# A change to a kernel

A Trainium2 kernel in Tile for eight cores. Each change is traced through the code before it is run; then its result is given, and at the end why.

## The inputs

From the reference program:

~~~python
D_MODEL = 1024
BATCH = 1
SEQ = 2048
DEPTH = 1
CHUNK = 64
WINDOW = 128
WINDOW_CHUNKS = WINDOW // CHUNK
N_Q_HEADS = 8
N_KV_HEADS = 2
Q_PER_KV = N_Q_HEADS // N_KV_HEADS
HEAD_DIM = 64
ATTN_WIDTH = N_Q_HEADS * HEAD_DIM
KV_WIDTH = N_KV_HEADS * HEAD_DIM
SSM_WIDTH = D_MODEL // 2
SSM_GROUP = 16
SSM_GROUPS = SSM_WIDTH // SSM_GROUP
SSM_STATE = 64
DT_MIN = 1e-3
DT_MAX = 1e-1
N_BRANCHES = 2
IN_WIDTH = ATTN_WIDTH + 2 * KV_WIDTH + SSM_WIDTH + N_BRANCHES * D_MODEL
D_FF = 2816
CONV_WIDTH = 3
REL_BUCKETS = 32
REL_MAX_DIST = 128
RMS_EPS = 1e-6
NEG_INF = -1e30
kernel_name = "hybrid_swa_sink_s5_convffn_block"
~~~

The reference program's inputs, by name, type and shape, before any split over the cores:

~~~text
x: bfloat16 [1, 2048, 1024]
w_in: bfloat16 [1, 1024, 3328]
attn_sinks: bfloat16 [1, 8]
w_attn_branch: bfloat16 [1, 512, 1024]
lam_re: bfloat16 [1, 32, 64]
lam_im: bfloat16 [1, 32, 64]
log_dt: bfloat16 [1, 32]
ssm_b_re: bfloat16 [1, 32, 64, 16]
ssm_b_im: bfloat16 [1, 32, 64, 16]
ssm_c_re: bfloat16 [1, 32, 16, 64]
ssm_c_im: bfloat16 [1, 32, 16, 64]
ssm_d: bfloat16 [1, 512]
w_glu: bfloat16 [1, 512, 512]
b_glu: bfloat16 [1, 512]
w_ssm_branch: bfloat16 [1, 512, 1024]
w_out: bfloat16 [1, 1024, 1024]
rel_bias: bfloat16 [32, 8]
norm_mix: bfloat16 [1, 1024]
norm_ffn: bfloat16 [1, 1024]
w_up: bfloat16 [1, 1024, 5632]
conv_w: bfloat16 [1, 3, 5632]
conv_b: bfloat16 [1, 5632]
w_down: bfloat16 [1, 2816, 1024]
norm_final: bfloat16 [1024]
~~~

## The kernel

This version passes the check below. Parts that the changes do not touch are left out, as marked.

~~~python
import math
import ml_dtypes
import numpy as np
import concourse.bass as bass
from concourse import mybir
from concourse import replica_groups as rgp
from concourse.libnrt import CoreAddress
ALL = ("core_a", "core_b", "hbm")
BF = mybir.dt.bfloat16
F32 = mybir.dt.float32
ALU = mybir.AluOpType
ACT = mybir.ActivationFunctionType
AX = mybir.AxisListType
ET = mybir.EngineType
D = 1024
KT = 8
TOK = 256
DFF = 2816
FT = 22
EPS = 1e-6
NEG = -1e30
T = 8
NCH = 256
GROUP = [list(range(8))]
def input_shard_spec():
    return {
        "x": (None, ALL, None),
        "lam_re": (None, ALL, None),
        "lam_im": (None, ALL, None),
        "log_dt": (None, ALL),
        "ssm_b_re": (None, ALL, None, None),
        "ssm_b_im": (None, ALL, None, None),
        "ssm_c_re": (None, ALL, None, None),
        "ssm_c_im": (None, ALL, None, None),
        "ssm_d": (None, ALL),
    }
def _t5_bucket(rel):
    nb, max_exact = 16, 8
    bucket = (rel > 0).astype(np.int32) * nb
    n = np.abs(rel)
    large = max_exact + (
        np.log(np.maximum(n, 1) / max_exact) / np.log(128 / max_exact) * (nb - max_exact)
    ).astype(np.int32)
    large = np.minimum(large, nb - 1)
    return bucket + np.where(n < max_exact, n, large)
def _bc(ap, axis, n):
    a = ap.unsqueeze(axis)
    shape = list(a.shape)
    shape[axis] = n
    return a.broadcast_to(shape)
def kernel(tc, ins, outs):
    nc = tc.nc
    out = outs[0]
    A = {k: ins[k][tuple(slice(None) for _ in ins[k].shape)] for k in ins}
# ... lines 55 to 68 left out
    bias_dram = nc.dram_tensor("bias_scratch", [64, 8, 320], BF)
    from contextlib import ExitStack
    with ExitStack() as es:
# ... lines 72 to 78 left out
        def sb(name, shape, dt=F32):
            return cp.tile(shape, dt, name=name)
        def mb(name, shape, dt=F32):
            return mp.tile(shape, dt, name=name)
        def pst(shape, dt=F32, name="pt"):
            return ps.tile(shape, dt, name=name, tag="ps")
        def wk(shape, dt=F32, tag="wk", bufs=2):
            return cur[0].tile(shape, dt, name=tag, tag=tag, bufs=bufs)
        man = es.enter_context(ExitStack())
        man.enter_context(tc.manual_schedule(engines={ET.PE, ET.DVE, ET.Activation, ET.SP, ET.Pool}))
        NP = 9
# ... lines 90 to 99 left out
        nc.scalar.dma_start(out=ident, in_=ident_t[:, :])
        nc.sync.dma_start(out=x_sb[:, 0, :], in_=xv[:, 0, :])
        nc.sync.dma_start(out=x_sb[:, 1, :], in_=xv[:, 1, :])
        nc.scalar.dma_start(out=vec_n[:], in_=A["norm_mix"].rearrange("o (k p) -> (o k) p", p=128))
        ldv = A["log_dt"][0:1, :].rearrange("o (a b) -> o b a", b=2)
# ... lines 105 to 138 left out
        def wchunk(view, pool=None, **kw):
            w = (pool or wp).tile([128, 2048], BF, name="w", **(kw or dict(tag="w")))
            k = view.shape[1]
            nc.sync.dma_start(out=w[:].rearrange("p (k n) -> p k n", k=k), in_=view)
            return w[:].rearrange("p (k n) -> p k n", k=k)
        win_v = A["w_in"][0].rearrange("(k p) n -> p k n", p=128)
        def win_chunk(c):
            return wchunk(win_v[:, :, c * 256 : (c + 1) * 256])
# ... lines 147 to 149 left out
        w_u = [win_chunk(3)]
        nc.sync.dma_start(out=lam_re[:], in_=A["lam_re"][0].rearrange("(a b) p -> (b p) a", b=2))
        nc.sync.dma_start(out=lam_im[:], in_=A["lam_im"][0].rearrange("(a b) p -> (b p) a", b=2))
        w_u.append(win_chunk(4))
        w_q0 = wchunk(win_v[:, 0:4, 0:512])
        nc.sync.dma_start(out=br[:], in_=A["ssm_b_re"][0].rearrange("(a b) p c -> (b p) a c", b=2))
        nc.sync.dma_start(out=bi[:], in_=A["ssm_b_im"][0].rearrange("(a b) p c -> (b p) a c", b=2))
        c2 = mb("c2", [64, 2, 2, 64], BF)
        for j, nm in enumerate(("ssm_c_re", "ssm_c_im")):
            v = A[nm][0].rearrange("g c p -> (g c) p")
            for dup in range(2):
                nc.sync.dma_start(out=c2[:, j, dup, :], in_=v)
        w_q = [w_q0, wchunk(win_v[:, 4:8, 0:512])]
        w_g = [win_chunk(5)]
        dsk = mb("dsk", [64, 1], BF)
        nc.sync.dma_start(out=dsk[:], in_=A["ssm_d"].rearrange("o c -> c o"))
        w_g.append(win_chunk(6))
        sink_b = mb("sink_b", [128, 8], BF)
        nc.sync.dma_start(out=sink_b[:], in_=A["attn_sinks"][0:1, :].broadcast_to([128, 8]))
        nc.sync.dma_start(out=vec_m[0:8, :], in_=A["norm_ffn"].rearrange("o (k p) -> (o k) p", p=128))
        nc.sync.dma_start(out=vec_m[8:12, :], in_=A["b_glu"].rearrange("o (k p) -> (o k) p", p=128))
        cv_n = sb("cv_n", [44, 4, 128], BF)
        nc.sync.dma_start(out=cv_n[:, 0:3, :], in_=A["conv_w"][0].rearrange("j (k p) -> k j p", p=128))
        nc.sync.dma_start(out=cv_n[:, 3, :], in_=A["conv_b"].rearrange("o (k p) -> (o k) p", p=128))
        def rstd_of(ss, ss_b, name):
            r = sb(name, [128, 1])
            dve.tensor_scalar(r[:], ss, ss_b, D * EPS, ALU.add, ALU.add)
            pool_e.tensor_tensor(r[:], r[:], mhalf[:], ALU.pow)
            return r
        wz = pst([128, 512])
        def pe_warm(n):
            for _ in range(n):
                pe.matmul(wz[:], zz[:, 0:128], zz[:], start=True, stop=True)
# ... lines 183 to 202 left out
        TWO_PI = 6.283185
        MAGIC = 12582912.0
# ... lines 205 to 207 left out
        xg = wk([128, KT * TOK], F32, "xg", 1)[:].rearrange("p (k t) -> p k t", k=KT)
        def x_hi(eng, k):
            src = xps[k // 4][:, k % 4, :]
            if eng is act:
                act.activation(xh[:, k, :], src, ACT.Copy, scale=gmix[:, k : k + 1])
            else:
                dve.tensor_scalar(xh[:, k, :], src, gmix[:, k : k + 1], None, ALU.mult)
        for k in range(4, 8):
# ... lines 216 to 228 left out
        KO = (4, 0, 5, 1, 6, 2, 7, 3)
        K4 = (4, 5, 6, 7, 0, 1, 2, 3)
        def k_mm(lo, ks, first, last):
            for k in ks:
                pe.matmul(k_ps[:], w_kv[:, k, 0:128], (xh, xl)[lo][:, k, :], start=first == (lo, k), stop=last == (lo, k))
        k_mm(0, KO[:5], (0, 4), None)
        for t in range(2):
# ... lines 236 to 246 left out
        def x_g(k):
            act.activation(xg[:, k, :], xps[k // 4][:, k % 4, :], ACT.Copy, scale=gmix[:, k : k + 1])
        def x_lo(k):
            pool_e.tensor_tensor(xl[:, k, :], xg[:, k, :], xh[:, k, :], ALU.subtract)
        def h_t(eng, k):
            eng.tensor_tensor(hT[:, k, :], xg[:, k, :], rrow[:], ALU.mult)
        for k in K4:
            x_g(k)
# ... lines 255 to 265 left out
        def u_mm(c):
            ups.extend(pst([128, TOK]) for _ in range(2))
            for k in (KO, K4)[c]:
                for m in (2 * c, 2 * c + 1):
                    pe.matmul(
                        ups[m][:], w_u[c][:, k, (m % 2) * 128 : (m % 2) * 128 + 128], (xh, hT)[c][:, k, :],
                        start=k == 4, stop=k == 3,
                    )
        def u_out(m):
            for hf in range(2):
                H = slice(64 * hf, 64 * hf + 64)
                src = ups[m][H, :].rearrange("p (c j s) -> p s j c", j=4, s=2)
                rsc = rrow[H, :].rearrange("p (c j s) -> p s j c", j=4, s=2)
                for s_ in range(2):
                    dst = u_send[64 * (1 - s_) : 64 * (1 - s_) + 64, 2 * m + hf]
                    if m < 2:
                        dve.tensor_tensor(dst, src[:, s_], rsc[:, s_], ALU.mult)
                    else:
                        act.activation(dst, src[:, s_], ACT.Copy)
        u_mm(0)
        bp = pst([8, 320])
# ... lines 287 to 347 left out
        ES, EC = rot[:, 0], rot[:, 1]
        tick = mb("tick", [1, 16], BF)
        nc.sync.dma_start(out=tick[:, 0:8], in_=u_send[0:1, 7, 3, 0:8])
        k_recv = mb("k_recv", [128, 8, 128], BF)
        v_recv = mb("v_recv", [64, 8, 128], BF)
        coll = ExitStack()
        cc = coll.enter_context(
            tc.collective(replica_groups=GROUP, shared_outs=[u_recv[:], k_recv[:], v_recv[:]], sems=2)
        )
        s_u, s_kv = cc.sems
        inc_u = cc.remote_dma_broadcast_einops(
            u_recv[:].rearrange("p r s c -> p r (s c)"),
            u_send.rearrange("p r s c -> p r (s c)"),
# ... lines 361 to 379 left out
        for ri in range(2):
            ctp = pst([128, 64], BF)
            pe.transpose(ctp[:], c2[:, ri].rearrange("p a b -> p (a b)"), ident[0:64, 0:64])
            for b in range(2):
                P = slice(64 * b, 64 * b + 64)
# ... lines 385 to 388 left out
        def q_mm(m):
            p = pst([128, TOK])
            for j in range(2 * KT):
                k = j % KT
                src = (xh, xl)[j // KT]
                lw = w_qp[:, k, m].rearrange("p kv d -> p (kv d)")
                pe.matmul(p[:], lw, src[:, k, :], start=j == 0, stop=j == 2 * KT - 1)
            return p
        def q_out(m, p):
            qf = wk([128, TOK], F32, "qf", 4)
            dve.scalar_tensor_tensor(qf[:], p[:], 0.125, rrow[:], ALU.mult, ALU.mult)
            act.activation(qT[:, 0, m, :], qf[:], ACT.Copy)
            return qf
        def q_lo(m, qf):
            pool_e.tensor_tensor(qT[:, 1, m, :], qf[:], qT[:, 0, m, :], ALU.subtract)
# ... lines 404 to 409 left out
        def att_mm(t):
            lg = [pst([128, 4, 128]) for _ in range(2)]
            lgs[t] = lg
            for m in range(4):
                for n, (qi, ki) in enumerate(((0, 0), (1, 0), (0, 1))):
                    for c in range(2):
                        for kv in range(2):
                            R = slice(64 * kv, 64 * kv + 64)
# ... lines 418 to 422 left out
        def att_max(t):
            ls = wk([128, KT * TOK], F32, "xg", 1)[:, 0:1024] if t == 0 else wk([128, 1024], F32, "ls1", 1)[:]
            ls = ls.rearrange("p (h k) -> p h k", h=8)
            lg = lgs[t]
# ... lines 427 to 437 left out
        def att_exp(t, hs):
            pb, ls = pbs[t]
            for h_ in hs:
                act.activation(
                    pb[:, h_, :], ls[:, h_, :], ACT.Exp, bias=mx[:, t, h_ : h_ + 1],
                    accum_out=sm[:, t, h_ : h_ + 1],
                )
            if 7 in hs:
                act.activation(esk[:, t, :], esk[:, t, :], ACT.Exp)
        def att_norm(t):
            pb = pbs[t][0]
            dve.tensor_tensor(sm[:, t, :], sm[:, t, :], esk[:, t, :], ALU.add)
            dve.tensor_scalar(sm[:, t, :], sm[:, t, :], 0.5, None, ALU.mult)
            dve.reciprocal(sm[:, t, :], sm[:, t, :])
            for h_ in range(8):
                dve.tensor_scalar(pb[:, h_, :], pb[:, h_, :], sm[:, t, h_ : h_ + 1], None, ALU.mult)
        def att_tr(t):
            pb = pbs[t][0]
            p1 = pst([128, 8, 128], BF)
            for h_ in range(8):
                pe.transpose(p1[:, h_, :], pb[:, h_, :], ident)
            pt1 = wk([128, 8, 128], BF, "pt1", 2)
            dve.tensor_copy(pt1[:], p1[:])
            return pt1
        def att_out(t, pt1):
            o = pst([128, 4, 128])
            for kv in range(2):
                C = slice(64 * kv, 64 * kv + 64)
                for c in range(2):
                    for m in range(4):
                        pe.matmul(
                            o[C, m, 64 * c : 64 * c + 64], v_sb[:, 2 * t + c, C],
                            pt1[:, 4 * kv + m, 64 * c : 64 * c + 64], start=True, stop=True,
                        )
            dve.tensor_copy(attnT[:, :, t * 128 : (t + 1) * 128], o[:])
        gates = mb("gates", [128, 16, TOK], BF)
        def gate(m):
            p = pst([128, TOK])
            w = w_g[m // 2]
            for k in range(KT):
                pe.matmul(p[:], w[:, k, (m % 2) * 128 : (m % 2) * 128 + 128], hT[:, k, :], start=k == 0, stop=k == KT - 1)
            act.activation(gates[:, m, :], p[:], ACT.Tanh, scale=0.5)
# ... lines 480 to 500 left out
        def fill():
            if fills:
                fills.pop(0)()
# ... lines 504 to 549 left out
        qps = [q_mm(m) for m in range(3)]
        inc_kv = cc.remote_dma_broadcast_einops(
            k_recv[:], k_send[:].rearrange("p a b -> p (a b)"), remote_sem=s_kv, repeat="R p f -> S p R f"
        )
        inc_kv += cc.remote_dma_broadcast_einops(
            v_recv[:], v_send[:], remote_sem=s_kv, repeat="R p f -> S p R f"
        )
        nc.sync.dma_start(out=tick[:, 8:16], in_=k_send[0:1, 1, 0:8])
        w_g += [win_chunk(8 + i) for i in range(-1, 5)]
        def rows_chunks(name, n_rows):
            v = A[name][0].rearrange("(k p) n -> p k n", p=128)
            return [wchunk(v[:, 2 * i : 2 * i + 2, :]) for i in range(n_rows // 256)]
        wab_v = A["w_attn_branch"][0].rearrange("(kv m d) n -> kv d m n", kv=2, d=64)
        w_ab = []
        for i in range(2):
            w = wp.tile([128, 2048], BF, name="w", tag="w")
            wv = w[:].rearrange("p (k n) -> p k n", k=2)
            for kv in range(2):
                nc.sync.dma_start(out=wv[64 * kv : 64 * kv + 64], in_=wab_v[kv][:, 2 * i : 2 * i + 2, :])
            w_ab.append(wv)
        w_glu = wchunk(A["w_glu"][0].rearrange("(k p) n -> p k n", p=128))
# ... lines 571 to 573 left out
        pool_e.tensor_scalar(npi[:], pw[:, 1], -1.0, None, ALU.mult)
        cc.wait_inc(s_u, inc_u, acquire=[u_recv[:]])
        cc.wait_inc(s_kv, inc_kv, acquire=[k_recv[:], v_recv[:]])
        coll.close()
        bb = mb("bb", [128, 2, 2, 16])
# ... lines 579 to 587 left out
        def gx_mid():
            qfs.append(q_out(0, qps[0]))
        def cprod(eng, o, pre, pim, vre, vim, write, tag, mid=None):
            for ri, (a0, b0, a1, b1) in enumerate(((pre, vre, pim, vim), (pre, vim, pim, vre))):
                if ri == 1 and mid:
                    mid()
                q0 = wk(o, F32, tag + "0", 1)
                q1 = wk(o, F32, tag + "1", 1)
                for a in range(2):
                    eng.tensor_tensor(q0[:, a], a0[a], b0[a], ALU.mult)
                    eng.tensor_tensor(q1[:, a], a1[a], b1[a], ALU.mult)
                for a in range(2):
                    for b in range(2):
                        P = slice(64 * b, 64 * b + 64)
                        dst = write(ri, a, b)
                        if ri == 0:
                            eng.tensor_tensor(dst, q0[P, a], q1[P, a], ALU.subtract)
                        else:
                            eng.tensor_tensor(dst, q0[P, a], q1[P, a], ALU.add)
        cprod(
            dve,
# ... lines 609 to 620 left out
        for ri in range(2):
            for a in range(2):
# ... lines 623 to 625 left out
                if ri == 0:
                    dve.tensor_copy(wst[:, ri, a], tp[:])
                else:
                    act.activation(wst[:, ri, a], tp[:], ACT.Copy)
        hmask = mb("hmask", [64, 1])
# ... lines 631 to 639 left out
        def q_mid():
            for m in range(3):
                q_lo(m, qfs[m])
# ... lines 643 to 720 left out
        dve.scalar_tensor_tensor(lall[0:64, 1, :], ident[0:64, 0:64], dskf[:], lp[:, 0:64], ALU.mult, ALU.add)
        dve.scalar_tensor_tensor(lall[64:128, 0, :], ident[0:64, 0:64], dskf[:], lp[:, 0:64], ALU.mult, ALU.add)
        dve.tensor_tensor(tmp[:], gr[:], EC, ALU.mult)
        dve.tensor_tensor(tmp2[:], gi[:], ES, ALU.mult)
        dve.tensor_tensor(hst[:, 0, :, 1:], tmp[:], tmp2[:], ALU.subtract)
        dve.tensor_tensor(hst[:, 1, :, 1:], wr[:], wi[:], ALU.add)
        att_norm(0)
        y_send = wk([128, 1024], BF, "xsend", 1)[:].rearrange("p (r c t) -> p r c t", r=8, c=32)
        y_recv = mb("y_recv", [128, 8, 32, 4], BF)
        ysv = y_send.rearrange("p r c t -> p (r c) t")
        for tau in range(4):
            p = pst([128, NCH])
            for j in range(tau + 1):
                d_ = tau - j
                pe.matmul(
                    p[:], lall[:, 2 * d_ : 2 * d_ + 2, :].rearrange("p l c -> p (l c)"), u_recv[:, :, j, :],
                    start=j == 0, stop=False,
                )
            for a in range(2):
                for ri in range(2):
                    pe.matmul(
                        p[:],
                        ca[:, ri, a, 2 * tau + 1 : 2 * tau + 3, :].rearrange("p l c -> p (l c)"),
                        hst[:, ri, a, 0:NCH],
                        start=False,
                        stop=a == 1 and ri == 1,
                    )
            act.activation(ysv[:, :, tau], p[:], ACT.Gelu_apprx_tanh)
        with tc.collective(replica_groups=GROUP, shared_outs=[y_recv[:]], sems=1) as cc:
            (s,) = cc.sems
            inc = cc.remote_dma_broadcast_einops(
                y_recv[:].rearrange("p r c t -> p r (c t)"),
                y_send.rearrange("p r c t -> p r (c t)"),
                remote_sem=s, rearrange="R p S f -> S p R f",
            )
            pt_0 = att_tr(0)
            att_norm(1)
            gate(12)
            att_out(0, pt_0)
            gate(13)
            pt_1 = att_tr(1)
            gate(14)
            att_out(1, pt_1)
            gate(15)
            cc.wait_inc(s, inc, acquire=[y_recv[:]])
        m1 = mb("m1", [128, 8, TOK], BF)
        def ab(m):
            p = pst([128, TOK])
            for k in range(4):
                pe.matmul(p[:], w_ab[k // 2][:, k % 2, m * 128 : (m + 1) * 128], attnT[:, k, :], start=k == 0, stop=k == 3)
            dve.scalar_tensor_tensor(m1[:, m, :], gates[:, m, :], 1.0, p[:], ALU.add, ALU.mult)
        for m in range(4):
            ab(m)
        y2 = mb("y2", [128, 4, TOK], BF)
        yrv = y_recv[:].rearrange("p (a b) c t -> p b a (c t)", b=2)
        y2v = y2[:].rearrange("p a (f q) -> p q a f", q=2)
        for b in range(2):
            for q in range(2):
                o, i = y2v[64 * b : 64 * b + 64, q], yrv[64 * q : 64 * q + 64, b]
                if b == 0:
                    dve.tensor_copy(o, i)
                else:
                    act.activation(o, i, ACT.Copy)
        ab(4)
        ab(5)
        yb = mb("yb", [128, 4, TOK], BF)
        for m in range(4):
            p = pst([128, TOK])
            for k in range(4):
                pe.matmul(p[:], w_glu[:, k, m * 128 : (m + 1) * 128], y2[:, k, :], start=k == 0, stop=k == 3)
            tg = wk([128, TOK], BF, "tg", 2)
            act.activation(tg[:], p[:], ACT.Tanh, scale=0.5, bias=bgh[:, m : m + 1])
            dve.scalar_tensor_tensor(yb[:, m, :], tg[:], 1.0, y2[:, m, :], ALU.add, ALU.mult)
        ab(6)
        ab(7)
        mixT = wk([128, KT, TOK], BF, "a4", 1)
        for m in range(8):
            p = pst([128, TOK])
            for k in range(4):
                pe.matmul(p[:], w_sb[k // 2][:, k % 2, m * 128 : (m + 1) * 128], yb[:, k, :], start=k == 0, stop=k == 3)
            m2 = wk([128, TOK], BF, "m2", 2)
            dve.scalar_tensor_tensor(m2[:], gates[:, 8 + m, :], 1.0, p[:], ALU.add, ALU.mult)
            dve.tensor_tensor(mixT[:, m, :], m1[:, m, :], m2[:], ALU.add)
        x2 = sb("x2", [128, 2, D])
        h2T = sb("h2T", [128, KT, TOK + 2], BF)
        hal_s = sb("hal_s", [16, D], BF)
        h2s = {}
        ss2 = mb("ss2", [128, 4])
        dve.memset(ss2[:], 0.0)
        def out_mm(t, hf, p=None, ks=range(KT)):
            S = slice(hf * 512, (hf + 1) * 512)
            if p is None:
                p = pst([128, 512])
            for k in ks:
                pe.matmul(
                    p[:], mixT[:, k, t * 128 : (t + 1) * 128], w_o[k // 2][:, k % 2, S],
                    start=k == 0, stop=k == KT - 1,
                )
            return p
        def out_x2(t, hf, p):
            S = slice(hf * 512, (hf + 1) * 512)
            dve.scalar_tensor_tensor(x2[:, t, S], p[:], 0.25, x_sb[:, t, S], ALU.mult, ALU.add)
            jn = wk([128, D], BF, f"junk{t}", 1)
            act.activation(jn[:, 0:512], x2[:, t, S], ACT.Square, accum_out=ss2[:, 2 * t + hf : 2 * t + hf + 1])
        def out_norm(t):
            r = rstd_of(ss2[:, 2 * t : 2 * t + 1], ss2[:, 2 * t + 1 : 2 * t + 2], f"rs2{t}")
            h2 = wk([128, D], BF, "h", 2)
            h2s[t] = h2
            act.activation(h2[:, 512:], x2[:, t, 512:], ACT.Copy, scale=r[:])
            dve.tensor_scalar(h2[:, 0:512], x2[:, t, 0:512], r[:], None, ALU.mult)
        def h2_tr(t):
            for hf in range(2):
                tp = pst([128, 4, 128], BF)
                for k in range(4):
                    kk_ = 4 * hf + k
                    pe.transpose(tp[:, k, :], h2s[t][:, kk_ * 128 : (kk_ + 1) * 128], ident)
                c = slice(2 + t * 128, 2 + (t + 1) * 128)
                if hf == 0:
                    for k in (0, 2):
                        dve.tensor_tensor(h2T[:, k : k + 2, c], tp[:, k : k + 2, :], _bc(vecs[:, k : k + 2], 2, 128), ALU.mult)
                else:
                    for k in range(4):
                        act.activation(h2T[:, 4 + k, c], tp[:, k, :], ACT.Copy, scale=vecs[:, 4 + k : 5 + k])
        for hf in range(2):
            out_x2(1, hf, out_mm(1, hf))
        out_norm(1)
        with tc.collective(replica_groups=GROUP, shared_outs=[hal_s[:]], sems=1) as cc:
            (s,) = cc.sems
            inc = cc.remote_dma_broadcast_einops(
                hal_s[:], h2s[1][126:128, :], remote_sem=s, repeat="R p f -> S (R p) f"
            )
            op = [out_mm(0, 0), out_mm(0, 1, ks=range(5))]
            out_x2(0, 0, op[0])
            h2_tr(1)
            out_mm(0, 1, op[1], range(5, KT))
            out_x2(0, 1, op[1])
            out_norm(0)
            cc.wait_inc(s, inc, acquire=[hal_s[:]])
        mixer.close()
        fp = es.enter_context(tc.sbuf_pool(name="fp", bufs=1, reuse_waits="tile"))
        cur[0] = es.enter_context(tc.sbuf_pool(name="fk", bufs=2, reuse_waits="tile"))
        wup_v = A["w_up"][0].rearrange("(k p) n -> p k n", p=128)
        wdn_v = A["w_down"][0].rearrange("(k p) n -> p k n", p=128)
        nfin = fp.tile([128, D], BF, name="nfin")
        w_up, w_dn = [], []
        for c in range(11):
            wv = wchunk(wup_v[:, :, c * 256 : (c + 1) * 256])
            wg = wchunk(wup_v[:, :, DFF + c * 256 : DFF + (c + 1) * 256])
            w_up.append((wv, wg))
            if c == 1:
                nc.sync.dma_start(out=nfin[:], in_=A["norm_final"].unsqueeze(0).broadcast_to([128, D]))
            if c > 1:
                w_dn.append(wchunk(wdn_v[:, 2 * c - 4 : 2 * c - 2, :], fp, tag=f"wd{c - 2}"))
        for c in (9, 10):
            w_dn.append(wchunk(wdn_v[:, 2 * c : 2 * c + 2, :], fp, tag=f"wd{c}"))
        gT = fp.tile([128, FT, TOK], BF, name="gT")
        def up_mm(p, i, side, c0, c1):
            w = w_up[i // 2][side]
            for k in range(KT):
                pe.matmul(
                    p[:, c0:c1], w[:, k, (i % 2) * 128 : (i % 2) * 128 + 128], h2T[:, k, c0:c1],
                    start=k == 0, stop=k == KT - 1,
                )
        ups = {}
        early = [(i // 2, i % 2) for i in range(6)]
        def early_mm(e):
            ups[e] = pst([128, TOK + 2])
            up_mm(ups[e], *e, 130, TOK + 2)
        for e in early[:5]:
            early_mm(e)
        hp_ = pst([128, KT, 2])
        for k in range(KT):
            pe.matmul(hp_[:, k, :], hal_s[:, k * 128 : (k + 1) * 128], ptab_s[0:16, 0:2], start=True, stop=True)
        dve.tensor_tensor(h2T[:, :, 0:2], hp_[:], _bc(vecs[:, 0:8], 2, 2), ALU.mult)
        h2_tr(0)
        early_mm(early[5])
        pend = []
        def flush():
            if pend:
                i, val, gt = pend.pop()
                gg = wk([128, TOK], BF, "gg", 3)
                act.activation(gg[:], gt[:], ACT.Gelu_apprx_tanh)
                pool_e.tensor_tensor(gT[:, i, :], gg[:], val[:], ALU.mult)
        o_recv = fp.tile([128, 8, D], BF, name="o_recv")
        groups = ((128, 64), (192, 32), (224, 32))
        o_h = [fp.tile([128, 8 * n], BF, name=f"o_h{g}") for g, (_, n) in enumerate(groups)]
        o_rech = [fp.tile([64, 8, D], BF, name=f"o_rech{g}") for g in range(2)]
        nf32 = fp.tile([128, D], BF, name="nf32")
        x2s, nfs, both, fold = [], {}, {}, []
        for g, (t0, n) in enumerate(groups):
            x2s.append(fp.tile([128, 8 * n], F32, name=f"x2s{g}"))
            fold += [(g, h) for h in range(128 // n)]
            if n not in nfs:
                nfs[n] = fp.tile([128, 8 * n], BF, name=f"nfs{n}")
                both[n] = fp.tile([128, 128], F32, name=f"both{n}")
                pool_e.tensor_tensor(both[n][:, 0:n], ident[:, 0:n], ident[:, n : 2 * n], ALU.add)
                for h in range(2, 128 // n):
                    pool_e.tensor_tensor(both[n][:, 0:n], both[n][:, 0:n], ident[:, h * n : h * n + n], ALU.add)
                for h in range(1, 128 // n):
                    pool_e.tensor_copy(both[n][:, h * n : h * n + n], both[n][:, 0:n])
        zero_d = [rec[:, r_, :] for rec in (o_recv, o_rech[0]) for r_ in range(1, 8)]
        zero_p = [o_rech[1][:, r_, c : c + 512] for r_ in range(1, 8) for c in (0, 512)]
        for i in range(FT):
            pp = []
            for side in range(2):
                if (i, side) in ups:
                    p = ups[(i, side)]
                    up_mm(p, i, side, 0, 130)
                else:
                    p = pst([128, TOK + 2])
                    up_mm(p, i, side, 0, TOK + 2)
                pp.append(p)
            a1, a2, a3 = [], [], []
            for side in range(2):
                f = i + side * FT
                a1.append(wk([128, TOK], F32, f"a1{side}", 3))
                act.activation(a1[side][:], pp[side][:, 2:], ACT.Identity, scale=cv[:, 2, f : f + 1], bias=cv[:, 3, f : f + 1])
            flush()
            for side in range(2):
                f = i + side * FT
                a2.append(wk([128, TOK], F32, f"a2{side}", 2))
                dve.scalar_tensor_tensor(a2[side][:], pp[side][:, 1 : TOK + 1], cv[:, 1, f : f + 1], a1[side][:], ALU.mult, ALU.add)
            for side in range(2):
                f = i + side * FT
                a3.append(wk([128, TOK], BF if side == 0 else F32, f"a3{side}", 3))
                dve.scalar_tensor_tensor(a3[side][:], pp[side][:, 0:TOK], cv[:, 0, f : f + 1], a2[side][:], ALU.mult, ALU.add)
            pend.append((i, a3[0], a3[1]))
            if i > 3 and fold:
                g, h = fold.pop(0)
                t0, n = groups[g]
                act.activation(
                    x2s[g][n * h : n * h + n, :], x2[t0 - 128 : t0 - 128 + n, 1, 8 * n * h : 8 * n * (h + 1)], ACT.Copy
                )
            if i == 16:
                pool_e.tensor_scalar(nf32[:], nfin[:], 32.0, None, ALU.mult)
                for n in nfs:
                    for h in range(128 // n):
                        pool_e.tensor_copy(nfs[n][n * h : n * h + n, :], nf32[n * h : n * h + n, 8 * n * h : 8 * n * (h + 1)])
            if i > 1 and zero_d:
                dve.memset(zero_d.pop(0), 0.0)
                pool_e.memset(zero_p.pop(0), 0.0)
        flush()
        ov = out[0].rearrange("(r t p) d -> t p r d", t=2, p=128)[0]
        og = [out[0].rearrange("(r q) f -> q r f", q=TOK)[t0 : t0 + n] for t0, n in groups]
        coll = ExitStack()
        recs = [o_recv[:], o_rech[0][:], o_rech[1][0:32], o_rech[1][32:64]]
        cc = coll.enter_context(tc.collective(replica_groups=GROUP, shared_outs=recs, sems=8))
        batches = (((1, 3), (3, 8)), ((1, 3), (3, 8)), ((1, 8),), ((1, 3), (3, 6), (6, 8)))
        sem_of = {}
        for n, bs in enumerate(batches):
            for b in bs:
                for r_ in range(*b):
                    sem_of[n, r_] = cc.sems[sum(len(x) for x in batches[:n]) + bs.index(b)]
        def gather(n):
            rec = recs[n]
            if n == 0:
                moves = [(rec[:, 0, :], lambda r_: rec[:, r_, :])]
            else:
                m = groups[n - 1][1]
                moves = [
                    (o_h[n - 1][m * h : m * h + m, :], lambda r_, h=h: rec[:, r_, 8 * m * h : 8 * m * (h + 1)])
                    for h in range(128 // m)
                ]
            for arm in tc.SwitchCoreId([mybir.EngineType.Pool], n=128):
                rank = arm.logical % 8
                first = arm.logical - rank
                tp_ = rgp.logical_to_physical_core_id(first, 0)
                if rank == 0:
                    if n == 0:
                        cc.wait_entry_barrier(synchronizes=recs)
                    for b in batches[n]:
                        tot = sum(
                            bin(rgp.get_dma_mask_from_physical(rgp.logical_to_physical_core_id(first + r_, 0), tp_)).count("1")
                            for r_ in range(*b)
                        )
                        cc.wait_inc(sem_of[n, b[0]], tot * len(moves), acquire=[rec[:, b[0] : b[1], :]])
                else:
                    sp = rgp.logical_to_physical_core_id(arm.logical, 0)
                    to = CoreAddress.from_physical(tp_)
                    for src, dst in moves:
                        cc.remote_dma(
                            dst(rank), src, remote_sem=sem_of[n, rank], pid=to.pnc, routing_id=to.rid,
                            dma_engine_mask=rgp.get_dma_mask_from_physical(sp, tp_),
                        )
        x3 = wk([128, D], F32, "x3", 1)
        x3n = wk([128, D], F32, "x3n", 1)
        jn = wk([128, 512], BF, "jn", 1)
        ssv = sb("ssv", [128, 2])
        dve.memset(ssv[:], 0.0)
        for n in range(2):
            S = slice(n * 512, (n + 1) * 512)
            p = pst([128, 512])
            for i in range(FT):
                pe.matmul(p[:], gT[:, i, 0:128], w_dn[i // 2][:, i % 2, S], start=i == 0, stop=i == FT - 1)
            dve.tensor_tensor(x3[:, S], p[:], x2[:, 0, S], ALU.add)
            act.activation(jn[:], x3[:, S], ACT.Square, accum_out=ssv[:, n : n + 1])
            dve.tensor_tensor(x3n[:, S], x3[:, S], nf32[:, S], ALU.mult)
        r = rstd_of(ssv[:, 0:1], ssv[:, 1:2], "rs3")
        act.activation(o_recv[:, 0, 0:384], x3n[:, 0:384], ACT.Copy, scale=r[:])
        dve.tensor_scalar(o_recv[:, 0, 384:], x3n[:, 384:], r[:], None, ALU.mult)
        gather(0)
        pending = []
        sends = []
        def finish(g, y3n, ssh, pieces):
            n = groups[g][1]
            rsum = pst([128, 1])
            for j in range(pieces):
                pe.matmul(rsum[:], both[n][:], ssh[:, j : j + 1], start=j == 0, stop=j == pieces - 1)
            r = sb(f"rsh{g}", [128, 1])
            dve.tensor_scalar(r[:], rsum[:], D * EPS, None, ALU.add)
            pool_e.tensor_tensor(r[:], r[:], mhalf[:], ALU.pow)
            act.activation(o_h[g][:, 0 : 3 * n], y3n[:, 0 : 3 * n], ACT.Copy, scale=r[:])
            dve.tensor_scalar(o_h[g][:, 3 * n :], y3n[:, 3 * n : 8 * n], r[:], None, ALU.mult)
            gather(1 + g)
        for g, (t0, n) in enumerate(groups):
            w = 8 * n
            pieces = ((0, w),) if g < 2 else ((0, 192), (192, 256))
            y3 = wk([128, 512], F32, "y3", 2)
            y3n = wk([128, 512], F32, "y3n", 2)
            ssh = sb(f"ssh{g}", [128, 2])
            dve.memset(ssh[:], 0.0)
            for j, (c0, c1) in enumerate(pieces):
                p = pst([128, c1 - c0])
                for i in range(FT):
                    if g > 0 and j == 0 and i == (11, 16, 20)[g]:
                        finish(*pending)
                    for h in range(128 // n):
                        pe.matmul(
                            p[n * h : n * h + n, :], gT[:, i, t0 : t0 + n],
                            w_dn[i // 2][:, i % 2, w * h + c0 : w * h + c1], start=i == 0, stop=i == FT - 1,
                        )
                S = slice(c0, c1)
                dve.tensor_tensor(y3[:, S], p[:], x2s[g][:, S], ALU.add)
                act.activation(jn[:, S], y3[:, S], ACT.Square, accum_out=ssh[:, j : j + 1])
                dve.tensor_tensor(y3n[:, S], y3[:, S], nfs[n][:, S], ALU.mult)
            pending = (g, y3n, ssh, len(pieces))
        finish(*pending)
        coll.close()
        for n, bs in enumerate(batches):
            for a, b in bs:
                if n == 0:
                    a = 0 if a == 1 else a
                    nc.sync.dma_start(out=ov[:, a:b, :], in_=o_recv[:, a:b, :])
                else:
                    if a == 1:
                        m = groups[n - 1][1]
                        for h in range(128 // m):
                            eng = nc.scalar if n == 3 else nc.sync
                            eng.dma_start(out=og[n - 1][:, 0, 8 * m * h : 8 * m * (h + 1)], in_=o_h[n - 1][m * h : m * h + m, :])
                    nc.sync.dma_start(out=og[n - 1][:, a:b, :], in_=recs[n][:, a:b, :])
~~~

## The check

Each version is built for the chip and then run in the instruction-level simulator with its race detector on. The run must end, and the outputs must be finite and agree with the reference within bounds. A version can fail by a data race, a semaphore race, a deadlock, NaN or inf, wrong values, a read of memory that it has not written, or a refusal by the build. The simulator fills memory that was never written with NaN and refuses most reads of bytes that still belong to an earlier tile. Tile gives a tile its slot at its first write; tiles of one tag take their slots in the order in which the code first writes them, while other ready work may be reordered; a deadlock over slots is found when the kernel is built. The race detector takes semaphore waits and drains, with what follows from them, as order. Queue order serves between TensorE's matmuls and transposes, except in the row-tile case below; on another engine it does not order a compute instruction's write after an earlier compute instruction's read, whatever the distance. It also counts as data races, when nothing orders them, two engines on one PSUM bank and 32-partition quadrant, reads included; two matmuls from different row tiles of one tiling mode into one bank and quadrant; and two Pool instructions in which different Q7 cores both read or both write the same 16 partitions, the cores being counted from each operand's start partition. A wait on an engine's compute instruction covers its earlier compute instructions. Most reads of SBUF or PSUM bytes last written under another tensor's name are refused, padding included.

## Change 1, to the kernel above

~~~diff
--- before.py
+++ after.py
@@ -965,7 +965,7 @@
         coll = ExitStack()
         recs = [o_recv[:], o_rech[0][:], o_rech[1][0:32], o_rech[1][32:64]]
         cc = coll.enter_context(tc.collective(replica_groups=GROUP, shared_outs=recs, sems=8))
-        batches = (((1, 3), (3, 8)), ((1, 3), (3, 8)), ((1, 8),), ((1, 3), (3, 6), (6, 8)))
+        batches = (((1, 3), (3, 8)), ((0, 3), (3, 8)), ((0, 8),), ((0, 3), (3, 6), (6, 8)))
         sem_of = {}
         for n, bs in enumerate(batches):
             for b in bs:
@@ -985,16 +985,9 @@
                 rank = arm.logical % 8
                 first = arm.logical - rank
                 tp_ = rgp.logical_to_physical_core_id(first, 0)
-                if rank == 0:
-                    if n == 0:
-                        cc.wait_entry_barrier(synchronizes=recs)
-                    for b in batches[n]:
-                        tot = sum(
-                            bin(rgp.get_dma_mask_from_physical(rgp.logical_to_physical_core_id(first + r_, 0), tp_)).count("1")
-                            for r_ in range(*b)
-                        )
-                        cc.wait_inc(sem_of[n, b[0]], tot * len(moves), acquire=[rec[:, b[0] : b[1], :]])
-                else:
+                if rank == 0 and n == 0:
+                    cc.wait_entry_barrier(synchronizes=recs)
+                if rank > 0 or n > 0:
                     sp = rgp.logical_to_physical_core_id(arm.logical, 0)
                     to = CoreAddress.from_physical(tp_)
                     for src, dst in moves:
@@ -1002,6 +995,13 @@
                             dst(rank), src, remote_sem=sem_of[n, rank], pid=to.pnc, routing_id=to.rid,
                             dma_engine_mask=rgp.get_dma_mask_from_physical(sp, tp_),
                         )
+                if rank == 0:
+                    for b in batches[n]:
+                        tot = sum(
+                            bin(rgp.get_dma_mask_from_physical(rgp.logical_to_physical_core_id(first + r_, 0), tp_)).count("1")
+                            for r_ in range(*b)
+                        )
+                        cc.wait_inc(sem_of[n, b[0]], tot * len(moves), acquire=[rec[:, b[0] : b[1], :]])
         x3 = wk([128, D], F32, "x3", 1)
         x3n = wk([128, D], F32, "x3n", 1)
         jn = wk([128, 512], BF, "jn", 1)
@@ -1034,7 +1034,7 @@
             gather(1 + g)
         for g, (t0, n) in enumerate(groups):
             w = 8 * n
-            pieces = ((0, w),) if g < 2 else ((0, 192), (192, 256))
+            pieces = ((0, w),)
             y3 = wk([128, 512], F32, "y3", 2)
             y3n = wk([128, 512], F32, "y3n", 2)
             ssh = sb(f"ssh{g}", [128, 2])
@@ -1058,13 +1058,7 @@
         coll.close()
         for n, bs in enumerate(batches):
             for a, b in bs:
-                if n == 0:
-                    a = 0 if a == 1 else a
-                    nc.sync.dma_start(out=ov[:, a:b, :], in_=o_recv[:, a:b, :])
-                else:
-                    if a == 1:
-                        m = groups[n - 1][1]
-                        for h in range(128 // m):
-                            eng = nc.scalar if n == 3 else nc.sync
-                            eng.dma_start(out=og[n - 1][:, 0, 8 * m * h : 8 * m * (h + 1)], in_=o_h[n - 1][m * h : m * h + m, :])
-                    nc.sync.dma_start(out=og[n - 1][:, a:b, :], in_=recs[n][:, a:b, :])
+                if n == 0 and a == 1:
+                    nc.sync.dma_start(out=ov[:, 0, :], in_=o_recv[:, 0, :])
+                dst = ov if n == 0 else og[n - 1]
+                nc.sync.dma_start(out=dst[:, a:b, :], in_=recs[n][:, a:b, :])
~~~

### Trace

1. The diff, hunk by hunk.
 - `batches`: the first batch of entries 1, 2 and 3 now starts at 0 instead of 1; entry 0 is unchanged. This touches `sem_of` and every loop over `batches`.
 - `gather`, first part: the entry barrier stays on rank 0 with n == 0. The sending branch changes from "rank other than 0" to `if rank > 0 or n > 0`.
 - `gather`, second part: the rank 0 waits move behind the sends.
 - `pieces`: group 2 computes one piece of 256 columns instead of 192 and 64.
 - Output DMAs: the separate stores from `o_h` to row block 0 disappear. Block 0 of groups 1 to 3 is now read from `recs[n][:, a:b, :]` with a = 0. Block 0 of n == 0 keeps its own store from `o_recv[:, 0, :]`.

2. Semaphores. The batch counts are 2 + 2 + 1 + 3 = 8, matching `sems=8`. For n = 1, `sem_of[1, 0]`, `[1, 1]` and `[1, 2]` are all `cc.sems[2]`, and `[1, 3]` to `[1, 7]` are `cc.sems[3]`. For n = 2, ranks 0 to 7 share `cc.sems[4]`. For n = 3, ranks 0 to 2 take `cc.sems[5]`, 3 to 5 `cc.sems[6]`, and 6 and 7 `cc.sems[7]`. Does any lookup fail? Rank 0 with n = 0 does not send, so `sem_of[0, 0]`, which is absent, is never asked for. In the wait, `sem_of[n, b[0]]` becomes `sem_of[1, 0]`, which exists. Every index is present.

3. Wait amounts. For n = 1, m = 64, so there are two moves. `tot` sums mask popcounts over ranks 0, 1 and 2, and is multiplied by 2. The senders on that semaphore are ranks 0, 1 and 2, each sending two moves with `dma_engine_mask=rgp.get_dma_mask_from_physical(sp, tp_)`. For rank 0, `sp` is `logical_to_physical_core_id(arm.logical, 0)` with `arm.logical == first`, so it equals `tp_`, and the summed term for r_ = 0 uses the same pair. Sent and awaited counts therefore come from the same expression. For n = 3, m = 32 gives four moves, the same on both sides. What the mask function returns for a core paired with itself is not visible, and the Trainium skill does not say; whatever nonempty mask it returns, the sums agree.

4. Can rank 0 block before its own send? In the arm of rank 0 for n = 1 the sends now precede `cc.wait_inc`, both on Pool. Had the wait stayed first, the self-send would have sat behind a wait that needs it. With the new order the increments are issued first. For n = 0, rank 0 waits for ranks 1 to 7 only, which send with no need for later rank 0 work. The next Pool work on rank 0 is the `pow` in `finish(0)`, which other cores do not depend on. No cycle is formed.

5. Source and destination of the self-send. The source `o_h[g]` is written by `act.activation(o_h[g][:, 0 : 3 * n], ...)` and `dve.tensor_scalar(o_h[g][:, 3 * n :], ...)` before `gather(1 + g)`, covering columns 0 to 8n. For g = 0, move h = 0 takes partitions 0 to 63 into `rec[:, 0, 0:512]` and h = 1 takes 64 to 127 into `rec[:, 0, 512:1024]`. For g = 2, four moves of 32 partitions and 256 columns fill 1024 columns of `o_rech[1][32:64, 0]`. Nothing else writes block 0 on core 0, and `cc.wait_inc` acquires `rec[:, 0:3, :]` (0:8 for n = 2) before the output DMA. On core 0 block 0 is whole and ordered.

6. Pieces. For group 2 the product is p of [128, 256] fp32, 1024 bytes, inside one 2 KiB bank. The matmuls write p[32h : 32h + 32, :] for h = 0 to 3 with rhs `w_dn[i // 2][:, i % 2, 256h : 256h + 256]`; h = 3 ends at 1024. Each h takes its own 32-partition quadrant, so the start flag of one group leaves another's bits alone: the Trainium skill's PSUM page gives the zero region as the bank by the quadrants written. With j = 0 only, `finish(*pending)` fires at i = 20 for g = 2 and i = 16 for g = 1, once each. `finish` for g = 2 runs with pieces = 1, reading `ssh[:, 0:1]`, whose column is set to zero and then written by `accum_out`. `y3` and `y3n` are 512 wide and the slices are 0:256. That change is sound.

7. Output shapes. `og[n - 1][:, 0:3, :]` is [64, 3, 1024] for n = 1 and `recs[1][:, 0:3, :]` is [64, 3, 1024]. For n = 2, [32, 8, 1024] on both sides; for n = 3, `o_rech[1][32:64]` gives [32, 3, 1024]. For n = 0, a is 1, then 3: the block 0 store plus 1:3 and 3:8. Coverage of all eight blocks is full, each row once.

8. Who writes the newly read bytes on every core? The closing loop is outside `SwitchCoreId`, so all eight cores issue `nc.sync.dma_start(out=dst[:, a:b, :], in_=recs[n][:, a:b, :])`. On core 0 block 0 comes from the self-send. On ranks 1 to 7 the sends go to `to = CoreAddress.from_physical(tp_)`, the first core of the group, so their own `recs` receive nothing. Local writes must supply the bytes there. `zero_d = [rec[:, r_, :] for rec in (o_recv, o_rech[0]) for r_ in range(1, 8)]` lists blocks 1 to 7: 7 of `o_recv`, 7 of `o_rech[0]`. `zero_p` lists `o_rech[1][:, r_, c : c + 512] for r_ in range(1, 8)`, 14 items. The loop pops one of each for i = 2 to 15, so all 14 of each run, and none names block 0.

9. Is block 0 filled elsewhere on ranks 1 to 7? For `o_recv` yes: `act.activation(o_recv[:, 0, 0:384], ...)` and `dve.tensor_scalar(o_recv[:, 0, 384:], ...)` run on every core. For `o_rech[0][:, 0, :]` and `o_rech[1][:, 0, :]` no printed line writes: the groups put their results into `o_h[g]`. The removed stores read row block 0 from `o_h`, which every core had written; the new stores read `o_rech` block 0 instead. On rank 1, the DMA for n = 1 with a:b = 0:3 reads 64 partitions of `o_rech[0][:, 0, :]`, 2048 bytes each, with no writer.

10. What such bytes hold. `fp` is opened after `mixer.close()`, so its tiles may lie over released mixer tiles, or over memory never touched. In the first case the simulator refuses a read of bytes still an earlier tile's; in the second the bytes are NaN filler. `shared_outs=recs` names the tiles but puts no data there, and the `acquire` sits in the rank 0 arm only. Both cases are a read of unwritten memory; no schedule changes it.

11. Weighing. Semaphore lookup, counts, send-before-wait order, the single 256-column piece and output shapes all hold. The fault is certain on ranks 1 to 7: the final stores of groups 1 to 3 read block 0 of `o_rech`, which only core 0 receives and which the zeroing skips. The forecast is a refused read of memory never written or still another tile's, met at the first of those output DMAs.

Verdict before the run: it reads memory that it has not written, or goes out of bounds (chance of passing: 6 in 100).

### Result

The version read memory that it had not written, or went out of bounds.

~~~text
concourse.bass_interp.WorkerFailure: Worker process crashed during simulation: 2 (exit code 1), 3 (exit code 1), 4 (exit code 1), 5 (exit code 1), 6 (exit code 1)
Worker 2 raised RuntimeError: Attempt to read data for sbuf tensor o_rech0_1589 (id: 215) accessed memory that's potentially conflicting with
- m1_1191 (line 82, id: 148)
(The other workers' errors are in this exception's `raised`, and on stderr.)
~~~

## Trying a fix

Steps 8 to 10 found it: worker 2's refused read of `o_rech0_1589` (id 215), over the bytes of `m1_1191` (id 148), is step 9's store of block 0. Block 0 of both `o_rech` tiles needs a local write; zeroing it keeps the self-send and merged stores.

~~~diff
--- before.py
+++ after.py
@@ -953,4 +953,6 @@
                 )
             if i == 16:
+                for rec in o_rech:
+                    dve.memset(rec[:, 0, :], 0.0)
                 pool_e.tensor_scalar(nf32[:], nfin[:], 32.0, None, ALU.mult)
                 for n in nfs:
~~~

Both memsets run on every core and cover all 64 partitions and 1024 columns of block 0, so the three merged stores read written bytes. On core 0 they precede `cc.wait_entry_barrier(synchronizes=recs)`, which stands on Pool before the self-sends. No tile, semaphore or Pool compute instruction is added. The remaining risk is the self-send itself, whose mask and ordering the first failure may have hidden; a pass is still more likely. Chance of passing: 70 in 100.

The patched version passed the check.

The pass confirms that a local writer for block 0 was what the check lacked. It bears out the self-send and its counts in the simulator; the patched version was not run on a chip. The patch cures the fault and keeps the change whole, at the price of two more DVE memsets. On ranks 1 to 7 block 0 of both `o_rech` tiles now holds zeros, not results. The `zero_d` and `zero_p` lists were another place to mend.

## Why change 1 failed

The rule that decides is the check's: bytes that still belong to an earlier tile, or were never written, may not be read by a store such as this, on any core that runs the store. In the passing kernel block 0 of groups 1 to 3 was stored straight from `o_h`, which every core writes, so the zeroing could skip that block.

On a chip, likely only the checker objects (not run): core 0's block 0 comes from its self-send, and the other cores' blocks 1 to 7 were zeros already in the passing kernel, so their outputs could not be the result.

The trace in hindsight. Step 8 decided it, with step 9.

Step 4 is false in its ground for "the self-send would have sat behind a wait". By default `cc.wait_inc` executes nothing and holds no engine; it declares a count, and later accesses of the buffers in `acquire=` wait for it. The self-send's destination does lie in the acquired buffer; whether it would have waited on that account in the other order, the runs do not show. The conclusion for the order as written, no cycle, stands, and the patched version ran to its end.

Step 1 is false in "keeps its own store": before the change, block 0 of n == 0 went out in one store with blocks 1 and 2, because `a = 0 if a == 1 else a`. The change gives it a store of its own.

Step 10 left open whether the bytes were NaN filler or another tile's; for the read that the message reports, they were another tile's. Its "released mixer tiles" rested on left-out lines, where `mixer` and `mp` are made. Step 3 left the self-pair mask open; the pass of the patched version bears out that sent and awaited counts agree, without showing the mask's value.

To carry over. When stores that run on every core are switched from a locally written tile to a receive buffer, check for each core that the newly read block has a writer, not only on the core that the sends target.
